# A change to a kernel

A Trainium2 kernel in raw Bass. Each change is traced through the code before it is run; then its result is given, and at the end why.

## The inputs

From the reference program:

~~~python
D_MODEL = 1024
BATCH = 1
SEQ = 256
DEPTH = 1
N_MEM = 256
D_MIX = D_MODEL
HEAD_DIM = 64
NSA_HEADS = 8
NSA_KV_HEADS = 2
NSA_WIDTH = NSA_HEADS * HEAD_DIM
NSA_KV_WIDTH = NSA_KV_HEADS * HEAD_DIM
CONV_WIDTH = D_MIX - NSA_WIDTH
CONV_K = 3
CMP_LEN = 32
CMP_STRIDE = 16
CMP_HIDDEN = 256
SEL_LEN = 64
N_SEL = 16
WINDOW = 512
Q_BLK = 128
ROPE_THETA = 10000.0
XATTN_HEADS = 4
XATTN_HEAD_DIM = D_MODEL // XATTN_HEADS
N_EXPERTS = 32
TOP_K = 4
D_FF = D_MODEL
SWIGLU_LIMIT = 7.0
SWIGLU_ALPHA = 1.702
MOE_BLK = 128
RMS_EPS = 1e-5
NEG_INF = -1e30
FORCED = 1e30
IN_SIZES = (NSA_WIDTH, NSA_KV_WIDTH, NSA_KV_WIDTH, NSA_KV_WIDTH, NSA_KV_WIDTH, NSA_KV_WIDTH, NSA_KV_WIDTH, 3 * NSA_HEADS, CONV_WIDTH, CONV_WIDTH, CONV_WIDTH)
IN_COLS = NSA_WIDTH + 6 * NSA_KV_WIDTH + 3 * NSA_HEADS + 3 * CONV_WIDTH
kernel_name = 'hymba_nsa_shortconv_moe_block'
~~~

The reference program's inputs, by name, type and shape:

~~~text
x: float32 [1, 256, 1024]
mem: float32 [1, 256, 1024]
positions: int32 [1, 256]
g_mix_norm: float32 [1, 1024]
w_mix_in: float32 [1, 1024, 2840]
cmp_pos_k: float32 [1, 32, 64]
cmp_pos_v: float32 [1, 32, 64]
cmp_w1_k: float32 [1, 2048, 256]
cmp_b1_k: float32 [1, 256]
cmp_w2_k: float32 [1, 256, 64]
cmp_w1_v: float32 [1, 2048, 256]
cmp_b1_v: float32 [1, 256]
cmp_w2_v: float32 [1, 256, 64]
conv_w: float32 [1, 3, 512]
g_nsa_out: float32 [1, 512]
g_conv_out: float32 [1, 512]
w_mix_out: float32 [1, 1024, 1024]
g_xattn_norm: float32 [1, 1024]
g_mem_norm: float32 [1, 1024]
w_xq: float32 [1, 1024, 1024]
w_xkv: float32 [1, 1024, 2048]
w_xo: float32 [1, 1024, 1024]
g_moe_norm: float32 [1, 1024]
w_router: float32 [1, 1024, 32]
b_router: float32 [1, 32]
w_gate_up: float32 [1, 32, 1024, 2048]
b_gate_up: float32 [1, 32, 2048]
w_down: float32 [1, 32, 1024, 1024]
b_down: float32 [1, 32, 1024]
g_final: float32 [1024]
~~~

## The kernel

This version passes the check below. Parts that the changes do not touch are left out, as marked.

~~~python
import math
import numpy as np
import concourse.bass as bass
from concourse import mybir
from contextlib import ExitStack
F32 = mybir.dt.float32
F32R = mybir.dt.float32r
BF16 = mybir.dt.bfloat16
I32 = mybir.dt.int32
ALU = mybir.AluOpType
ACT = mybir.ActivationFunctionType
AX = mybir.AxisListType.X
P = 128
BANK = 512
D = 1024
S = 256
T = S // P
KC = D // P
HD = 64
G, J = 2, 4
# ... lines 21 to 24 left out
NCMP, CSTR, CLEN, CHID = 15, 16, 32, 256
MC = CLEN * HD // P
XH, XD = 4, 256
E = 32
FF = 1024
LIM, ALPHA = 7.0, 1.702
SLOTS = 64
ROUNDS = S // SLOTS
RING = 11
# ... lines 34 to 42 left out
R_MIX, R_XA, R_MEM, R_MOE, R_NSA, R_CNV, R_B1, R_CW, R_POS, R_END, R_XG = 0, 8, 16, 24, 32, 36, 40, 44, 56, 88, 88
def links(eng, default):
    count = {}
    def link(ins, sem=None):
        sem = default if sem is None else sem
        key = id(sem)
        count[key] = count.get(key, 0) + 1
        ins.then_inc(sem, 1)
        eng.wait_ge(sem, count[key])
    return link
def trunk(nc, x, mem, positions, g_mix_norm, w_mix_in, cmp_pos_k, cmp_pos_v, cmp_w1_k, cmp_b1_k,
# ... lines 54 to 57 left out
    with ctx:
# ... lines 59 to 71 left out
        XM = sb("XM", [P, 4096])
        MK = sb("MK", [P, 2048 + SMALL])
        convT = sb("convT", [P, CC, S])
        A = sb("A", [P, 8192])
        H = sb("H", [P, T, D])
        XMT = sb("XMT", [P, 4096])
        QK = sb("QK", [P, 4096])
        for part, whole in ((QK_p, QK), (R_p, R), (XM_p, XM), (MK_p, MK), (convT_p, convT), (A_p, A), (H_p, H), (XMT_p, XMT)):
            assert nc.lookup_mloc(part).addr == nc.lookup_mloc(whole).addr
        XS_p, MV_p = XM_p[:, 0:2048], XM_p[:, 2048:4096]
        XS = XM[:, 0:2048].rearrange("p (t n) -> p t n", t=T)
        KT = XM[:, 2048:4096].rearrange("p (k n) -> p k n", k=KC)
        mkf = MK[:, 0:2048]
# ... lines 85 to 88 left out
        ROW_AT = [(R, R_p, kc * ROWC) for kc in range(6)] + [(R, R_p, 22528), (A, A_p, ROWB * ROWC)]
# ... lines 90 to 113 left out
        prm = sb("prm", [P, R_END + KC])
        ones = sb("ones", [P, 1])
        eps = sb("eps", [P, 1])
        ss = sb("ss", [P, 4])
        rst = sb("rst", [P, 4])
# ... lines 119 to 125 left out
        QA, KA = QK[:, 0:2048], QK[:, 2048:4096]
# ... lines 127 to 132 left out
        qT = QA[:, 1024:2048].rearrange("p (j n) -> p j n", j=J)
# ... lines 134 to 179 left out
        UNITS_X, UNITS_V, UNITS, UNITS_O = 3 * KC, 5 * KC, 7 * KC, 9 * KC
# ... lines 181 to 212 left out
        U_FIRST = 2
        U_AT = {0: 6, 1: 3, 2: 5, 3: 4, 4: 4, 5: 4, 6: 4}
        U_AHEAD = 5
        KV_AFTER = {0: 0, 2: 2, 4: 4, 6: 6}
# ... lines 217 to 221 left out
        h_hi = XMT_p[:, 0:2048].rearrange("p (k n) -> p k n", k=KC)
        h_lo = XMT_p[:, 2048:4096].rearrange("p (k n) -> p k n", k=KC)
# ... lines 224 to 230 stand in the diff
        b_raw = convT[:].rearrange("p c n -> p (c n)")[:, 0:BD]
        b_dense = XMT[:, 2048:2048 + 3 * BD // 2].bitcast(BF16).rearrange("p (k n) -> p k n", k=3)
        b_prt = A[0:96, 4096:4096 + BW // 2].bitcast(BF16)
        gcl, ucl, sgm, hmf, orow = (A[:, 5632 + 512 * i:6144 + 512 * i] for i in range(5))
# ... lines 235 to 241 stand in the diff
        xgT = cvf[:, 0:512].rearrange("p (m n) -> p m n", m=KC)
        selT = cvf[:, 512:768]
        selx = cvf[:, 768:896].rearrange("p (t n) -> p t n", t=T)
# ... lines 245 to 249 left out
        bdiff = cvf[0:96, 896:960]
        bsel = cvf[0:96, 960:992].bitcast(BF16)
        lead = cvf[0:96, 992:992 + E]
        rtf = A[:, 7680:8192]
        rank = rtf[:, 0:SLOTS]
        lg = rtf[:, 64:128].rearrange("p (t e) -> p t e", t=T)
        gt = rtf[:, 128:192].rearrange("p (t e) -> p t e", t=T)
        eq = rtf[:, 192:256].rearrange("p (t e) -> p t e", t=T)
        cum = rtf[:, 256:320].rearrange("p (t e) -> p t e", t=T)
        gex = rtf[:, 320:384].rearrange("p (t e) -> p t e", t=T)
        top = rtf[:, 384:400].rearrange("p (t e) -> p t e", t=T)
        need, gsum, gneg = rtf[:, 400:402], rtf[:, 402:404], rtf[:, 404:406]
# ... lines 262 to 267 stand in the diff
        flg = sb("flg", [1, ROUNDS], I32)
        tri = cvf[:, 256:384]
# ... lines 270 to 277 left out
        def bank(i, n=1):
            return ps[:, i * BANK:(i + n) * BANK]
        G_BANK, U_BANK, O_BANK, X_BANK, Y_BANK = 0, 1, 2, 3, 4
# ... lines 281 to 291 left out
        ld_bias, act_part = sem("ld_bias"), sem("act_part")
# ... lines 293 to 295 left out
        pool_moe = sem("pool_moe")
        dve_part = sem("dve_part")
        dve_seq, act_seq = sem("dve_seq"), sem("act_seq")
# ... lines 299 to 319 left out
        pe_two, dve_two, act_two = sem("pe_two"), sem("dve_two"), sem("act_two")
        act_sp, dve_sp = sem("act_sp"), sem("dve_sp")
        act_rt, dve_rt = sem("act_rt"), sem("dve_rt")
        pe_s2, dve_m2, act_e2, dve_sum2 = sem("pe_s2"), sem("dve_m2"), sem("act_e2"), sem("dve_sum2")
        pe_xo, dve_h2 = sem("pe_xo"), sem("dve_h2")
        pe_lg, dve_ng, act_gx, dve_g, pe_cnt, dve_flg = (sem("pe_lg"), sem("dve_ng"), sem("act_gx"), sem("dve_g"),
                                                        sem("pe_cnt"), sem("dve_flg"))
        arrived = [sem(f"arrived{i}") for i in range(RING)]
        freed = sem("freed")
        m_selx, m_selg, m_bsel, m_gath, m_xg = sem("m_selx"), sem("m_selg"), sem("m_bsel"), sem("m_gath"), sem("m_xg")
# ... lines 330 to 332 left out
        m_y, m_xr, m_xT = sem("m_y"), sem("m_xr"), sem("m_xT")
# ... lines 334 to 345 left out
        CNV_GROUP = [(0, 2), (0, 2), (1, 3), (1, 3), (1, 3), (2, 3), (2, 3), (2, 3)]
        TWO = {x: n + 1 for n, x in enumerate([
# ... lines 348 to 353 stand in the diff
        A_EXP, B_EXP = E - 2, E - 1
        G_EXP = A_EXP - 2 * RING
# ... lines 356 to 363 left out
        def ring_slot(k, j):
            return fill_no(k, j) % RING
# ... lines 366 to 374 left out
        with nc.Block() as block:
            @block.sync
            def _(sp):
# ... lines 378 to 422 left out
                def fill(e, j, slot):
                    if j < GU_FILLS:
                        src = w_gate_up[0, e, j * 2 * P:(j + 1) * 2 * P, :].rearrange("o (p c) n -> p (o c n)", c=2)
                    else:
                        f = (j - GU_FILLS) * 4 * P
                        src = w_down[0, e, f:f + 4 * P, :].rearrange("o (p c) n -> p (o c n)", c=4)
                    return sp.dma_start(ring[slot], src)
                def fill_half(n, h):
                    k, j = STREAM[n]
                    c = slice(h, h + 1) if j < GU_FILLS else slice(2 * h, 2 * h + 2)
                    if j < GU_FILLS:
                        src = w_gate_up[0, k:k + 1, j * 2 * P:(j + 1) * 2 * P, :].rearrange("o (p c) n -> p (o c) n", c=2)
                    else:
                        f = (j - GU_FILLS) * 4 * P
                        src = w_down[0, k:k + 1, f:f + 4 * P, :].rearrange("o (p c) n -> p (o c) n", c=4)
# ... lines 438 to 440 left out
                for n, (k, j) in enumerate(STREAM):
                    if n == FILLS * G_EXP + 2:
                        sp.wait_ge(dve_flg, 1)
                        more = sp.value_load(flg[0:1, 1:2], min_val=0, max_val=1)
                        with sp.If(more > 0):
                            with sp.Fori(0, ROUNDS - 1) as r:
                                on = sp.value_load(flg[0:1, bass.ds(r + 1, 1)], min_val=0, max_val=1)
                                with sp.If(on > 0):
                                    with sp.Fori(0, E) as e:
                                        for i in range(FILLS):
                                            sp.wait_ge(g_freed, r * (E * FILLS) + e * FILLS + i + 1)
# ... lines 452 to 457 stand in the diff
                    if n == 5:
                        sp.wait_ge(pe_s2, T)
# ... lines 460 to 474 stand in the diff
                        for h in range(2):
# ... lines 476 to 481 stand in the diff
                        fill_half(n, 0)
# ... lines 483 to 503 left out
            def _(pool):
# ... lines 505 to 544 left out
                link(nc.gpsimd.iota(iot.rearrange("p (s n) -> p s n", s=2), pattern=[[0, 2], [1, SLOTS]], base=0,
                                    channel_multiplier=0, allow_small_or_imprecise_dtypes=True), pool_moe)
# ... lines 547 to 552 left out
                link(nc.gpsimd.iota(rank, pattern=[[1, SLOTS]], base=1, channel_multiplier=0,
                                    allow_small_or_imprecise_dtypes=True), pool_moe)
                link(nc.gpsimd.iota(koff, pattern=[[-SLOTS, ROUNDS]], base=-1, channel_multiplier=0,
                                    allow_small_or_imprecise_dtypes=True), pool_moe)
# ... lines 557 to 562 stand in the diff
                def root(t, src, junk):
                    link(nc.scalar.activation(junk, src, ACT.Square, accum_out=ss[:, t:t + 1]))
                    return nc.scalar.activation(rst[:, t:t + 1], ss[:, t:t + 1], ACT.Sqrt, bias=eps[:], scale=1.0 / D)
# ... lines 566 to 568 left out
                def x_high(b):
# ... lines 570 to 572 left out
                    for a in range(2):
                        c = 2 * b + a
                        nc.scalar.activation(x_hi[:, c, :], bank(3 + 4 * (b % 2))[:, a * S:(a + 1) * S], ACT.Copy,
                                             scale=gmx[:, c:c + 1]).then_inc(act_xhi, 1)
                def row_high(kc):
# ... lines 578 to 580 left out
                    base, _, at = ROW_AT[kc]
# ... lines 582 to 693 left out
                def kv_out(i):
                    q, t = i // T, i % T
                    act.wait_ge(pe_unit, (q + 4) * KC)
                    dst = MV if q < 2 else k_rows
                    nc.scalar.activation(dst[:, t, (q % 2) * BANK:(q % 2 + 1) * BANK], bank(UNIT_BANKS[3 + q][t]), ACT.Copy,
                                         scale=rst[:, 2 + t:3 + t]).then_inc(act_kv, 1)
# ... lines 700 to 737 left out
                def o_high(t):
                    act.wait_ge(pe_pv, t + 1)
                    o = bank(7 if t == 0 else 3).rearrange("p (j n) -> p j n", j=J)
                    for j in range(J):
                        nc.scalar.activation(mix_hi[0][:, j, t * P:(t + 1) * P], o[:, j, :], ACT.Copy,
                                             scale=prm[:, R_NSA + j:R_NSA + j + 1]).then_inc(act_thi, 1)
# ... lines 744 to 749 left out
                for n in range(T * J):
# ... lines 751 to 754 left out
                        pt_out(n - 1)
# ... lines 756 to 761 stand in the diff
                            hidden_exp()
# ... lines 763 to 765 left out
                    if n == 3:
# ... lines 767 to 773 stand in the diff
                        weight_high(i)
                        i += 1
                act.wait_ge(pe_ss, 1)
                nc.scalar.activation(gsr[:, 0:2], bank(3)[:, 0:2], ACT.Sqrt, bias=eps[:], scale=1.0 / CONVW).then_inc(act_sst, 1)
# ... lines 778 to 785 left out
                nc.scalar.activation(gsr[:, 2:4], bank(2)[:, 0:2], ACT.Sqrt, bias=eps[:], scale=1.0 / NSA).then_inc(act_sst, 1)
                def second(what, t, b, dst, scale=None):
                    act.wait_ge(pe_two, TWO[what, t])
                    nc.scalar.activation(dst, bank(b), ACT.Copy, scale=1.0 if scale is None else scale).then_inc(act_two, 1)
                def split_high(what, t, dst):
# ... lines 791 to 802 stand in the diff
                    unit_high(u)
                for t in range(T):
                    act.wait_ge(dve_h1, T + t + 1)
                    root(t, H[:, t, :], sq_junk[t]).then_inc(act_rt, 1)
# ... lines 807 to 810 left out
                act.wait_ge(dve_rt, 1)
# ... lines 812 to 823 left out
                def pv_second(t):
                    act.wait_ge(pe_two, TWO["pv", t])
                    act.wait_ge(dve_sum2, t + 1)
                    for h in (2, 3):
                        ins = nc.scalar.activation(XS[:, t, h * XD:(h + 1) * XD], bank(4 * t + 3)[:, (h - 2) * XD:(h - 1) * XD],
# ... lines 829 to 845 left out
                nc.scalar.copy(b_dense[:, 2, :], b_raw).then_inc(act_part, 1)
                pv_second(1)
                for u in range(UNITS_O + 6, UNITS_O + 8):
                    unit_high(u)
# ... lines 850 to 870 stand in the diff
                    act.wait_ge(freed, FILLS * (k + 1))
                    nc.scalar.copy(orow, bank(O_BANK)).then_inc(m_o, 1)
# ... lines 873 to 876 left out
                with act.If(more > 0):
                    with act.Fori(0, ROUNDS - 1) as r:
                        on = act.value_load(flg[0:1, bass.ds(r + 1, 1)], min_val=0, max_val=1)
                        with act.If(on > 0):
                            with act.Fori(0, E) as e:
                                act.wait_ge(g_gath, r * (2 * E) + e * 2 + 1)
                                nc.scalar.copy(hmf, bank(X_BANK)).then_inc(g_sg, 1)
                                act.wait_ge(g_gcl, r * E + e + 1)
                                nc.scalar.activation(sgm, gcl, ACT.Sigmoid, scale=ALPHA).then_inc(g_sg, 1)
                                act.wait_ge(g_tr, r * E + e + 1)
                                nc.scalar.copy(hmf, bank(O_BANK)).then_inc(g_hT, 1)
                                act.wait_ge(g_freed, r * (E * FILLS) + e * FILLS + FILLS + SPARE)
                                nc.scalar.copy(orow, bank(O_BANK)).then_inc(g_o, 1)
                for k in range(G_EXP, A_EXP):
# ... lines 891 to 897 stand in the diff
                act.wait_ge(m_gcl, B_EXP + 1)
                nc.scalar.activation(sgm, gcl, ACT.Sigmoid, scale=ALPHA).then_inc(m_sg, 1)
                link(nc.scalar.activation(rst[:, 2:3], eps[:], ACT.Sqrt))
                act.wait_ge(m_tr, B_EXP + 1)
                nc.scalar.copy(sgm, bank(X_BANK)).then_inc(m_hT, 1)
                act.wait_ge(freed, DN_A)
                nc.scalar.copy(orow, bank(O_BANK)).then_inc(m_o, 1)
                act.wait_ge(freed, FILLS * E)
                nc.scalar.copy(orow_b, bank(U_BANK)).then_inc(m_o, 1)
# ... lines 907 to 912 left out
            def _(dve):
# ... lines 914 to 931 left out
                def unit_low(u):
                    dve.wait_ge(act_uhi, u + 1)
                    if UNITS <= u < UNITS_O:
                        V.scalar_tensor_tensor(low(u), raw(u), prm[:, R_XA + u % KC:R_XA + u % KC + 1], high(u),
                                               ALU.mult, ALU.subtract).then_inc(dve_ulo, 1)
                    else:
                        V.tensor_tensor(low(u), raw(u), high(u), ALU.subtract).then_inc(dve_ulo, 1)
# ... lines 939 to 1192 left out
                for u in range(UNITS, UNITS + 2):
                    unit_low(u)
                o_low(1)
                for u in range(UNITS + 2, UNITS + 4):
# ... lines 1197 to 1207 stand in the diff
                def reciprocal_root(t, i):
                    dve.wait_ge(act_rt, T * i + t + 1)
                    link(V.reciprocal(rst[:, t:t + 1], rst[:, t:t + 1]), dve_rt)
                def first_half(x, t):
                    return x[:, t, 0:4, :].rearrange("p c n -> p (c n)")
                def split_low(what, t, high, low):
                    for h in range(2):
                        dve.wait_ge(act_sp, SPLIT[what, t] + h + 1)
# ... lines 1216 to 1248 left out
                def pv_first(t):
# ... lines 1250 to 1253 left out
                    V.tensor_tensor(XS[:, t, 0:BANK].rearrange("p (h n) -> p h n", h=2),
                                    bank(4 * t + 2).rearrange("p (h n) -> p h n", h=2),
                                    csm[:, XH * t:XH * t + 2].unsqueeze(2).to_broadcast([P, 2, XD]), ALU.mult
                                    ).then_inc(dve_two, 1)
                first("pT", 0, 0, P2T[:, 0, 0:2].rearrange("p h m n -> p (h m n)"))
                max2(1)
                for u in range(UNITS_O, UNITS_O + 3):
                    unit_low(u)
                pv_first(0)
                first("pT", 1, 4, P2T[:, 1, 0:2].rearrange("p h m n -> p (h m n)"))
# ... lines 1264 to 1284 stand in the diff
                    link(V.tensor_scalar(eq[:, t, :], lg[:, t, :], fourth, None, ALU.is_equal))
                    V.tensor_tensor_scan(cum[:, t, :], eq[:, t, :], zer, -4.0, ALU.add, ALU.add)
                    link(V.tensor_reduce(need[:, t:t + 1], gt[:, t, :], AX, ALU.add, negate=True))
                    link(V.scalar_tensor_tensor(eq[:, t, :], cum[:, t, :], need[:, t:t + 1], eq[:, t, :], ALU.is_le, ALU.mult))
                    link(V.tensor_tensor(gt[:, t, :], gt[:, t, :], eq[:, t, :], ALU.add), dve_g)
                    link(V.tensor_scalar(gneg[:, t:t + 1], top[:, t, 0:1], -1.0, None, ALU.mult), dve_ng)
                token_rows(0, 0)
# ... lines 1292 to 1307 stand in the diff
                                         koff.unsqueeze(2).to_broadcast([P, ROUNDS, E]), ALU.add))
                def build_selx(dst, c):
# ... lines 1310 to 1312 left out
                def build_selg(dst, c, e):
                    for t in range(T):
                        yield V.tensor_scalar(dst[:, t, :], iot, keys[:, t, c], gtab[:, t, e], ALU.is_equal, ALU.mult)
                def xg_out(dst):
                    return V.tensor_tensor(dst, bank(U_BANK).rearrange("p (m n) -> p m n", m=KC),
# ... lines 1318 to 1338 stand in the diff
                    link(ins, m_selg)
                dve.wait_ge(pe_cnt, T + 1)
# ... lines 1341 to 1344 left out
                def expert(k):
# ... lines 1346 to 1350 left out
                    V.scalar_tensor_tensor(ucl, ucl, 1.0, gcl, ALU.add, ALU.mult).then_inc(m_swi, 1)
                    dve.wait_ge(m_swi, 2 * k + 2)
# ... lines 1353 to 1359 stand in the diff
                    if k + 2 < E:
                        for ins in build_selx(selx, col(k + 2)):
                            ins.then_inc(m_selx, 1)
                    if k + 1 < E:
                        for ins in build_selg(selg, col(k + 1), col(k + 1)):
                            ins.then_inc(m_selg, 1)
                        dve.wait_ge(m_bias, k + 1)
                        V.tensor_scalar(bsel, bdiff, float(k + 1), None, ALU.is_equal).then_inc(m_bsel, 1)
# ... lines 1368 to 1402 left out
                def swiglu(k):
# ... lines 1404 to 1407 left out
                    V.scalar_tensor_tensor(ucl, ucl, 1.0, gcl, ALU.add, ALU.mult).then_inc(m_swi, 1)
                    dve.wait_ge(m_swi, 2 * k + 2)
                    dve.wait_ge(m_sg, k + 1)
# ... lines 1411 to 1417 stand in the diff
                dve.wait_ge(m_sgT, A_EXP + 1)
                V.tensor_copy(selT, bank(G_BANK)[:, 0:S]).then_inc(m_sTc, 1)
                for ins in build_selg(selg, col(B_EXP), col(B_EXP)):
                    ins.then_inc(m_selg, 1)
                dve.wait_ge(freed, GU_B)
                swiglu(B_EXP)
                dve.wait_ge(m_sgT, B_EXP + 1)
# ... lines 1425 to 1434 left out
            def _(pe):
                mm = nc.tensor.matmul
                def tr(dst, src):
                    k = src.shape[0]
                    return nc.tensor.transpose(dst, src, ident[0:k, 0:k])
                def keep_warm(n, b=0):
                    for _ in range(n):
                        mm(bank(b)[:, 0:P], ident[:], ident[:], start=True, stop=True)
# ... lines 1443 to 1736 left out
                def eight_transposes(what, t, src):
                    for c in range(KC):
                        last = tr(bank(4 * t + c // 4)[:, (c % 4) * P:(c % 4 + 1) * P], src[:, c * P:(c + 1) * P])
                    last.then_inc(pe_two, 1)
                def ready(what, t):
                    pe.wait_ge(dve_two, EVICT[what, t])
                    pe.wait_ge(act_two, EVICT[what, t])
# ... lines 1744 to 1753 left out
                def half_rows(t, n, chunks=range(KC)):
                    for c in chunks:
# ... lines 1756 to 1762 stand in the diff
                            last.then_inc(pe_unit, 1)
                    return last
# ... lines 1765 to 1770 left out
                query_rows(0, 1).then_inc(pe_two, 1)
# ... lines 1772 to 1794 left out
                def pv2(t):
# ... lines 1796 to 1800 left out
                    last.then_inc(pe_two, 1)
# ... lines 1802 to 1807 left out
                half_rows(0, 0, range(4))
                ready("pv", 1)
# ... lines 1810 to 1853 stand in the diff
                            last = mm(bank(X_BANK)[s * SLOTS:(s + 1) * SLOTS, :], sel[:, t, :], H[:, t, s * BANK:(s + 1) * BANK],
                                      start=(t == 0), stop=(t == 1), skip_group_check=True)
                    return last
                def gather_transposes():
                    rows = hmf.rearrange("p (a n c) -> p a c n", a=2, c=2)
                    for a in range(2):
# ... lines 1860 to 1869 stand in the diff
                        for b, at in ((G_BANK, 0), (U_BANK, FF)):
# ... lines 1871 to 1893 left out
                def scatter(t, selT=selT, orow=orow):
                    for s in range(2):
# ... lines 1896 to 1907 stand in the diff
                    scatter(0)
                    scatter(1).then_inc(m_y, 1)
                def expert(k):
                    pe.wait_ge(m_bsel, k + 1)
# ... lines 1912 to 1920 stand in the diff
                        pe.wait_ge(m_selx, T * (k + 2))
                        gather(selx).then_inc(m_gath, 1)
                    if k == 0:
                        pe.wait_ge(dve_flg, 1)
                    elif k != G_EXP:
                        if k == 1:
# ... lines 1927 to 1933 stand in the diff
                    h_transposes().then_inc(m_tr, 1)
# ... lines 1935 to 1937 left out
                    bias(O_BANK, 2 * FF, bsel).then_inc(m_bias, 1)
                    for i in range(FILLS - GU_FILLS):
                        j = GU_FILLS + i
                        pe.wait_ge(arrived[ring_slot(k, j)], ring_at(k, j))
# ... lines 1942 to 1950 left out
                with pe.If(more > 0):
# ... lines 1952 to 1979 left out
                    mm(bank(G_BANK)[:, 0:P], ident[:], ident[:], start=True, stop=True).then_inc(g_done, 1)
# ... lines 1981 to 1983 left out
                def gate_up_all(k):
# ... lines 1985 to 1991 stand in the diff
                        gate_up(j, xgT, ring[ring_slot(k, j)]).then_inc(freed, 1)
                def down_ready(k, i):
                    j = GU_FILLS + i
                    pe.wait_ge(arrived[ring_slot(k, j)], ring_at(k, j))
                    return ring[ring_slot(k, j)]
# ... lines 1997 to 2003 stand in the diff
                h_transposes().then_inc(m_tr, 1)
# ... lines 2005 to 2007 left out
                bias(O_BANK, 2 * FF, bsel).then_inc(m_bias, 1)
                gate_up_all(B_EXP)
                down(0, down_ready(A_EXP, 0)).then_inc(freed, 1)
                pe.wait_ge(m_h, B_EXP + 1)
                h_transposes(X_BANK).then_inc(m_tr, 1)
# ... lines 2013 to 2048 left out
~~~

## The check

Each version is built for the chip and then run in the instruction-level simulator with its race detector on. The run must end, and the outputs must be finite and agree with the reference within bounds. A version can fail by a data race, a semaphore race, a deadlock, NaN or inf, wrong values, a read of memory that it has not written, or a refusal by the build. The simulator fills memory that was never written with NaN and refuses most reads of bytes that still belong to an earlier tile.

## Change 1, to the kernel above

~~~diff
--- before.py
+++ after.py
@@ -224,7 +224,7 @@
         sq_junk = [QK[:, 2048 + t * D:2048 + (t + 1) * D] for t in range(T)]
         P2T = xtf.rearrange("p (t h m n) -> p t h m n", t=T, h=XH, m=2)
         R_slot = [R[:, f * 4096:(f + 1) * 4096] for f in range(6)]
-        ring = [R_slot[0], R_slot[2], R_slot[1], R_slot[3], A[:, 0:4096], XM[:, :], R_slot[4], QK[:, :], R_slot[5], XMT[:, :],
+        ring = [R_slot[0], R_slot[2], R_slot[3], R_slot[1], A[:, 0:4096], XM[:, :], R_slot[4], QK[:, :], R_slot[5], XMT[:, :],
                 MK[:, MOE_KEEP:MOE_KEEP + 4096]]
         BW = 2 * FF + D
         BD = BW // 4
@@ -235,7 +235,7 @@
         hTm = hmf.rearrange("p (c n) -> p c n", c=4)
         hT_b, selT_b, orow_b = sgm.rearrange("p (c n) -> p c n", c=4), gcl[:, 0:S], hmf
         junk = [A[:, 6144:7168], A[:, 6144:7168]]
-        h2T = A[:, 5632:7680].rearrange("p (k n) -> p k n", k=KC)
+        h2T = XMT[:, 0:2048].rearrange("p (k n) -> p k n", k=KC)
         h2_junk = convT[:].rearrange("p c n -> p (c n)")[:, 384:896].bitcast(BF16)
         early_junk = convT[:].rearrange("p c n -> p (c n)")
         cvf = convT[:].rearrange("p c n -> p (c n)")
@@ -262,6 +262,8 @@
         koff = rtf[:, 408:408 + ROUNDS]
         zer = rtf[:, 416:448]
         b_late = rtf[:, 448:448 + E]
+        lgp = mkf[:, 320:448]
+        rsum = mkf[:, 448:448 + E]
         w_late = cvf[:, 0:KC * E].rearrange("p (k e) -> p k e", k=KC)
         cmx = mkf[0:1, 704:705]
         token = mkf[0:1, 705:705 + SPARE + 1]
@@ -348,6 +350,7 @@
             ("h1T", 0), ("h1T", 1), ("q", 0), ("qT", 0), ("q", 1), ("qT", 1), ("pT", 0), ("pv", 0),
             ("pT", 1), ("oT", 0), ("pv", 1), ("oT", 1), ("h2T", 0), ("h2T", 1), ("h2T", 2)])}
         EVICT = {x: n + 1 for n, x in enumerate(x for x in TWO if x[0] not in ("h1T", "oT"))}
+        EARLY, LATE = 1, 0
         SPLIT = {("h1T", 0): 0, ("h1T", 1): 2, ("oT", 0): 4, ("oT", 1): 6}
         def chunked(w):
             return w.rearrange("(k p) n -> p k n", p=P)
@@ -452,6 +455,8 @@
                                             fill(bass.ds(e, 1), i, spare_slot(i)).then_inc(g_arr[i % SPARE], 16)
                             sp.wait_ge(g_done, 1)
                     if n == 2:
+                        sp.wait_ge(pe_two, TWO["qT", 0])
+                    if n == 3:
                         sp.wait_ge(pe_two, TWO["q", 1])
                         sp.dma_start(b_raw[:, 0:BANK], b_gate_up[0].rearrange("e (q n) -> (e q) n", q=4)).then_inc(ld_bias, 16)
                         sp.dma_start(b_raw[:, BANK:BD], b_down[0].rearrange("e (q n) -> (e q) n", q=4)).then_inc(ld_bias, 16)
@@ -460,15 +465,16 @@
                         fill_half(5, 1)
                         sp.wait_ge(act_part, 2)
                         for part in range(3):
-                            rows = b_prt[part * E:(part + 1) * E, :]
-                            sp.dma_start(rows[:, 0:2 * FF].rearrange("e (q n) -> e q n", q=4), b_dense[:, part, 0:BANK]).then_inc(ld_bias, 16)
-                            sp.dma_start(rows[:, 2 * FF:BW].rearrange("e (q n) -> e q n", q=4), b_dense[:, part, BANK:BD]).then_inc(ld_bias, 16)
+                            sp.dma_start(b_prt[part * E:(part + 1) * E, :].rearrange("e (q n) -> e q n", q=4), b_dense[:, part, :]
+                                         ).then_inc(ld_bias, 16)
+                        sp.wait_ge(pool_moe, 2)
+                        sp.wait_ge(dve_two, EVICT["pv", 1])
+                        sp.wait_ge(act_two, EVICT["pv", 1])
+                        fill(slice(1, 2), 4, ring_slot(1, 4)).then_inc(arrived[ring_slot(1, 4)], 16)
                         sp.wait_ge(pe_two, TWO["oT", 1])
                         fill_half(5, 0)
-                        sp.wait_ge(ld_bias, 16 * (2 + 6))
+                        sp.wait_ge(ld_bias, 16 * (2 + 3))
                         fill_half(9, 1)
-                        sp.wait_ge(pool_moe, 11)
-                        fill(slice(1, 2), 4, ring_slot(1, 4)).then_inc(arrived[ring_slot(1, 4)], 16)
                         for h in range(2):
                             sp.wait_ge(pe_unit, UNITS + 4 * (h + 1))
                             fill_half(6, h)
@@ -476,6 +482,7 @@
                             sp.wait_ge(pe_xo, 3 + h)
                             fill_half(7, h)
                             fill_half(8, h)
+                        sp.wait_ge(pe_lg, 3)
                         fill_half(9, 0)
                     if n in (RING, RING + GU_FILLS):
                         sp.wait_ge(pe_xo, 5 if n == RING else 6)
@@ -557,6 +564,10 @@
                 link(nc.gpsimd.memset(tri, 0.0))
                 link(nc.gpsimd.affine_select(out=tri, in_=tri, compare_op=ALU.is_ge, fill=1.0, base=0,
                                              pattern=[[-1, P]], channel_multiplier=1), pool_moe)
+                link(nc.gpsimd.memset(rsum, 0.0))
+                for j in range(4):
+                    link(nc.gpsimd.affine_select(out=rsum, in_=rsum, compare_op=ALU.not_equal, fill=1.0, base=-E * j,
+                                                 pattern=[[-1, E]], channel_multiplier=1), pool_moe)
             @block.scalar
             def _(act):
                 link = links(act, act_seq)
@@ -756,6 +767,8 @@
                     if n == 1:
                         hidden_out()
                     if n == 4:
+                        kv_out(KV_AFTER[n])
+                        kv_out(KV_AFTER[n] + 1)
                         o_high(0)
                     for i_u in range(U_AT.get(n, 0)):
                         if n == 1 and i_u == 1:
@@ -767,7 +780,7 @@
                         cmp_out()
                     if n == 6:
                         o_square(0)
-                    if n in KV_AFTER:
+                    if n in KV_AFTER and n != 4:
                         kv_out(KV_AFTER[n])
                         kv_out(KV_AFTER[n] + 1)
                     for _ in MIX_AT.get(n, []):
@@ -791,12 +804,6 @@
                     act.wait_ge(pe_two, TWO[what, t])
                     for h in range(2):
                         nc.scalar.copy(dst[:, 4 * h:4 * h + 4, :], bank(4 * t + h).rearrange("p (c n) -> p c n", c=4)).then_inc(act_sp, 1)
-                def second_gain(what, t, row):
-                    act.wait_ge(pe_two, TWO[what, t])
-                    for c in range(4, KC):
-                        ins = nc.scalar.activation(h2T[:, c, t * P:(t + 1) * P], bank(4 * t + 1)[:, (c - 4) * P:(c - 3) * P],
-                                                   ACT.Copy, scale=prm[:, row + c:row + c + 1])
-                    ins.then_inc(act_two, 1)
                 def last_half(x, t):
                     return x[:, t, 4:8, :].rearrange("p c n -> p (c n)")
                 for u in range(UNITS + 4, UNITS + 8):
@@ -850,21 +857,20 @@
                 split_high("oT", 1, o_hi[1])
                 for u in range(UNITS_O + 8, UNITS_O + 16):
                     unit_high(u)
-                for t in range(T):
-                    act.wait_ge(dve_h2, 3 + t)
-                    root(t, H[:, t, :], h2_junk).then_inc(act_rt, 1)
-                    if t == 0:
-                        second_gain("h2T", t, R_MOE)
-                for t in range(T):
-                    act.wait_ge(dve_ng, t + 1)
+                act.wait_ge(dve_h2, 3)
+                root(EARLY, H[:, EARLY, :], h2_junk).then_inc(act_rt, 1)
+                act.wait_ge(pe_lg, 1)
+                nc.scalar.copy(lgp, bank(6)[:, 0:P]).then_inc(act_rt, 1)
+                act.wait_ge(dve_h2, 4)
+                root(LATE, H[:, LATE, :], h2_junk).then_inc(act_rt, 1)
+                for i, t in enumerate((EARLY, LATE)):
+                    act.wait_ge(dve_ng, i + 1)
                     nc.scalar.activation(gex[:, t, :], lg[:, t, :], ACT.Exp, bias=gneg[:, t:t + 1]).then_inc(act_gx, 1)
-                act.wait_ge(m_gath, 1)
-                nc.scalar.copy(hmf, bank(X_BANK)).then_inc(m_xr, 1)
                 def expert(k):
                     act.wait_ge(m_gcl, k + 1)
                     nc.scalar.activation(sgm, gcl, ACT.Sigmoid, scale=ALPHA).then_inc(m_sg, 1)
                     if k + 1 < E:
-                        act.wait_ge(m_gath, k + 2)
+                        act.wait_ge(m_gath, k + 1)
                         nc.scalar.copy(hmf, bank(X_BANK)).then_inc(m_xr, 1)
                     act.wait_ge(m_tr, k + 1)
                     nc.scalar.copy(hmf, bank(O_BANK)).then_inc(m_hT, 1)
@@ -891,7 +897,7 @@
                     expert(k)
                 act.wait_ge(m_gcl, A_EXP + 1)
                 nc.scalar.activation(sgm, gcl, ACT.Sigmoid, scale=ALPHA).then_inc(m_sg, 1)
-                act.wait_ge(m_gath, B_EXP + 1)
+                act.wait_ge(m_gath, B_EXP)
                 nc.scalar.copy(hmf, bank(X_BANK)).then_inc(m_xr, 1)
                 act.wait_ge(m_tr, A_EXP + 1)
                 nc.scalar.copy(hmf, bank(O_BANK)).then_inc(m_hT, 1)
@@ -1197,11 +1203,9 @@
                     unit_low(u)
                 dve.wait_ge(act_sst, 2)
                 link(V.reciprocal(gsr[:, 2:4], gsr[:, 2:4]))
-                def gain_rows(what, t, row, n):
-                    dve.wait_ge(pe_two, TWO[what, t + n])
-                    V.tensor_tensor(h2T[:, 4 * n:4 * n + 4, t * P:(t + 1) * P], bank(4 * t + n).rearrange("p (c n) -> p c n", c=4),
-                                    prm[:, row + 4 * n:row + 4 * n + 4].unsqueeze(2).to_broadcast([P, 4, P]), ALU.mult
-                                    ).then_inc(dve_two, 1)
+                def gain_rows(t, n):
+                    return V.tensor_tensor(h2T[:, 4 * n:4 * n + 4, t * P:(t + 1) * P], bank(4 * t + n).rearrange("p (c n) -> p c n", c=4),
+                                           prm[:, R_MOE + 4 * n:R_MOE + 4 * n + 4].unsqueeze(2).to_broadcast([P, 4, P]), ALU.mult)
                 def first(what, t, b, dst):
                     dve.wait_ge(pe_two, TWO[what, t])
                     V.tensor_copy(dst, bank(b)).then_inc(dve_two, 1)
@@ -1264,21 +1268,18 @@
                 unit_low(UNITS_O + 3)
                 split_low("oT", 0, o_hi[0], o_lo[0])
                 pv_first(1)
-                for u in range(UNITS_O + 4, UNITS_O + 6):
+                for u in range(UNITS_O + 4, UNITS_O + 8):
                     unit_low(u)
                 split_low("oT", 1, o_hi[1], o_lo[1])
-                for u in range(UNITS_O + 6, UNITS_O + 8):
-                    unit_low(u)
                 def token_rows(t, n):
                     if (t, n) == (1, 0):
                         dve.wait_ge(pe_unit, UNITS + KC)
                     else:
-                        dve.wait_ge(pe_xo, 1 + n + 2 * t)
+                        dve.wait_ge(pe_xo, {(0, 0): 1, (1, 1): 2, (0, 1): 4}[t, n])
                     hn = H[:, t, n * BANK:(n + 1) * BANK]
                     link(V.tensor_tensor(hn, hn, bank(4 * t + 2 + n), ALU.add), dve_h2)
-                def top_four(t):
-                    dve.wait_ge(pe_lg, t + 1)
-                    link(V.scalar_tensor_tensor(lg[:, t, :], bank(4 * t + 2)[:, 0:E], rst[:, t:t + 1], b_late, ALU.mult, ALU.add))
+                def top_four(t, logits):
+                    link(V.scalar_tensor_tensor(lg[:, t, :], logits, rst[:, t:t + 1], b_late, ALU.mult, ALU.add))
                     link(V.max(top[:, t, :], lg[:, t, :]))
                     fourth = top[:, t, 3:4]
                     V.tensor_scalar(gt[:, t, :], lg[:, t, :], fourth, None, ALU.is_gt)
@@ -1292,16 +1293,30 @@
                 for u in range(UNITS_O + 8, UNITS_O + 16):
                     unit_low(u)
                 token_rows(1, 0)
+                token_rows(1, 1)
+                dve.wait_ge(pe_two, TWO["h2T", 0])
+                gain_rows(EARLY, 0)
+                gain_rows(EARLY, 1).then_inc(dve_two, 1)
+                dve.wait_ge(pe_two, TWO["h2T", 1])
+                gain_rows(LATE, 0).then_inc(dve_two, 1)
+                dve.wait_ge(act_rt, T + 1)
+                link(V.reciprocal(rst[:, EARLY:EARLY + 1], rst[:, EARLY:EARLY + 1]), dve_rt)
+                dve.wait_ge(pool_moe, 15)
+                dve.wait_ge(pe_lg, 2)
+                top_four(EARLY, bank(6)[:, P:P + E])
+                def places(t, n):
+                    dve.wait_ge(pe_cnt, n)
+                    link(V.scalar_tensor_tensor(cum[:, t, :], bank(3 + 4 * t)[:, 0:E], 1.0, gt[:, t, :], ALU.add, ALU.mult))
+                    link(V.tensor_scalar(selx[:, t, :], rank, cum[:, t, 0:1], rst[:, t:t + 1], ALU.is_equal, ALU.mult), m_selx)
                 token_rows(0, 1)
-                gain_rows("h2T", 0, R_MOE, 0)
-                reciprocal_root(0, 1)
-                gain_rows("h2T", 1, R_MOE, 0)
-                token_rows(1, 1)
-                gain_rows("h2T", 1, R_MOE, 1)
-                dve.wait_ge(pool_moe, 11)
-                top_four(0)
-                reciprocal_root(1, 1)
-                top_four(1)
+                places(EARLY, 1)
+                dve.wait_ge(pe_two, TWO["h2T", 2])
+                gain_rows(LATE, 1).then_inc(dve_two, 1)
+                dve.wait_ge(act_rt, T + 3)
+                link(V.reciprocal(rst[:, LATE:LATE + 1], rst[:, LATE:LATE + 1]), dve_rt)
+                dve.wait_ge(pe_lg, 3)
+                top_four(LATE, bank(2)[:, 0:E])
+                places(LATE, 2)
                 def make_keys(t):
                     link(V.tensor_tensor(keys[:, t, 0:ROW].rearrange("p (r e) -> p r e", r=ROUNDS),
                                          cum[:, t, :].unsqueeze(1).to_broadcast([P, ROUNDS, E]),
@@ -1318,21 +1333,20 @@
                                            prm[:, R_XG:R_XG + KC].unsqueeze(2).to_broadcast([P, KC, SLOTS]), ALU.mult)
                 def col(e):
                     return slice(e, e + 1)
-                for t in range(T):
-                    dve.wait_ge(pe_cnt, t + 1)
-                    link(V.scalar_tensor_tensor(cum[:, t, :], bank(3 + 4 * t)[:, 0:E], 1.0, gt[:, t, :], ALU.add, ALU.mult))
-                    link(V.tensor_scalar(selx[:, t, :], rank, cum[:, t, 0:1], rst[:, t:t + 1], ALU.is_equal, ALU.mult), m_selx)
-                make_keys(0)
-                make_keys(1)
+                link(V.tensor_scalar(bsel, bdiff, 0.0, None, ALU.is_equal), m_bsel)
+                make_keys(EARLY)
+                for a in range(2):
+                    dve.wait_ge(m_xT, a + 1)
+                    c = slice(4 * a, 4 * a + 4)
+                    link(V.tensor_tensor(xgT[:, c, :], bank(6)[:, 4 * a * SLOTS:4 * (a + 1) * SLOTS].rearrange("p (m n) -> p m n", m=4),
+                                         prm[:, R_XG + 4 * a:R_XG + 4 * a + 4].unsqueeze(2).to_broadcast([P, 4, SLOTS]), ALU.mult), m_xg)
+                make_keys(LATE)
                 dve.wait_ge(act_gx, 2)
                 link(V.tensor_tensor(gex, gex, gt, ALU.mult))
                 link(V.tensor_reduce(gsum, gex, AX, ALU.add))
                 link(V.reciprocal(gsum, gsum))
                 for t in range(T):
                     link(V.tensor_scalar(gtab[:, t, :], gex[:, t, :], gsum[:, t:t + 1], None, ALU.mult))
-                link(V.tensor_scalar(bsel, bdiff, 0.0, None, ALU.is_equal), m_bsel)
-                dve.wait_ge(m_xT, 1)
-                link(xg_out(xgT), m_xg)
                 for ins in build_selx(selx, col(1)):
                     link(ins, m_selx)
                 for ins in build_selg(selg, col(0), col(0)):
@@ -1353,7 +1367,7 @@
                     dve.wait_ge(m_sg, k + 1)
                     V.tensor_tensor(ucl, ucl, sgm, ALU.mult).then_inc(m_h, 1)
                     if k + 1 < E:
-                        dve.wait_ge(m_xT, k + 2)
+                        dve.wait_ge(m_xT, k + 3)
                         xg_out(xgT).then_inc(m_xg, 1)
                     dve.wait_ge(m_sgT, k + 1)
                     V.tensor_copy(selT, bank(G_BANK)[:, 0:S]).then_inc(m_sTc, 1)
@@ -1411,7 +1425,7 @@
                     V.tensor_tensor(ucl, ucl, sgm, ALU.mult).then_inc(m_h, 1)
                 dve.wait_ge(freed, GU_A)
                 swiglu(A_EXP)
-                dve.wait_ge(m_xT, B_EXP + 1)
+                dve.wait_ge(m_xT, B_EXP + 2)
                 xg_out(xgT).then_inc(m_xg, 1)
                 dve.wait_ge(m_bias, A_EXP + 1)
                 V.tensor_scalar(bsel, bdiff, float(B_EXP), None, ALU.is_equal).then_inc(m_bsel, 1)
@@ -1756,7 +1770,7 @@
                         u = UNITS_O + n * KC + c
                         if c % 4 == 0:
                             pe.wait_ge(dve_sp, SPLIT["oT", t] + c // 4 + 1)
-                        if t == 0:
+                        if t == n:
                             pe.wait_ge(dve_ulo, u + 1)
                         last = split_mm(bank(4 * t + 2 + n), o_hi[t][:, c, :], o_lo[t][:, c, :], high(u), low(u), c)
                         if (t, n) == (1, 0):
@@ -1810,44 +1824,62 @@
                 eight_transposes("oT", 1, XS[:, 1, :])
                 half_rows(0, 0, range(4, KC)).then_inc(pe_xo, 1)
                 half_rows(1, 0)
-                half_rows(0, 1).then_inc(pe_xo, 1)
+                half_rows(1, 1).then_inc(pe_xo, 1)
                 def router(t, chunks):
                     for kc in chunks:
                         last = mm(bank(4 * t + 2)[:, 0:E], h2T[:, kc, t * P:(t + 1) * P], w_late[:, kc, :],
                                   start=(kc == 0), stop=(kc == KC - 1))
                     return last
+                def router_parts(t):
+                    for kc in range(KC):
+                        j = kc % 4
+                        last = mm(bank(6)[j * E:(j + 1) * E, 0:P], w_late[:, kc, :], h2T[:, kc, t * P:(t + 1) * P],
+                                  start=(kc < 4), stop=(kc >= 4), skip_group_check=True)
+                    return last
                 def four_transposes(n, src):
                     for c in range(4 * n, 4 * n + 4):
-                        last = tr(bank(4 + n)[:, (c % 4) * P:(c % 4 + 1) * P], src[:, c * P:(c + 1) * P])
+                        last = tr(bank(n)[:, (c % 4) * P:(c % 4 + 1) * P], src[:, c * P:(c + 1) * P])
                     last.then_inc(pe_two, 1)
-                half_rows(1, 1, range(4)).then_inc(pe_xo, 1)
-                pe.wait_ge(dve_h2, 3)
-                eight_transposes("h2T", 0, H[:, 0, :])
-                four_transposes(0, H[:, 1, :])
-                half_rows(1, 1, range(4, KC)).then_inc(pe_xo, 1)
-                ready("h2T", 0)
-                pe.wait_ge(pool_moe, 11)
-                router(0, range(4))
                 def y_start(t, cols=range(2)):
                     for n in cols:
                         mm(bank(Y_BANK + 2 * t + n), ident[:], H[:, t, n * BANK:(n + 1) * BANK], start=True, stop=False,
                            skip_group_check=True)
+                half_rows(0, 1, range(2))
+                pe.wait_ge(dve_h2, 3)
+                eight_transposes("h2T", EARLY, H[:, EARLY, :])
+                half_rows(0, 1, range(2, 4)).then_inc(pe_xo, 1)
+                four_transposes(0, H[:, LATE, :])
+                pe.wait_ge(dve_two, EVICT["h2T", 0])
+                pe.wait_ge(pool_moe, 15)
+                router_parts(EARLY).then_inc(pe_lg, 1)
+                half_rows(0, 1, range(4, 6))
+                pe.wait_ge(act_rt, T + 2)
+                mm(bank(6)[:, P:P + E], lgp, rsum, start=True, stop=True, skip_group_check=True).then_inc(pe_lg, 1)
+                half_rows(0, 1, range(6, KC)).then_inc(pe_xo, 1)
+                pe.wait_ge(dve_two, EVICT["h2T", 1])
+                router(LATE, range(4))
+                pe.wait_ge(dve_g, 1)
+                mm(bank(7)[:, 0:E], tri, gt[:, EARLY, :], start=True, stop=True).then_inc(pe_cnt, 1)
                 pe.wait_ge(dve_h2, 4)
-                four_transposes(1, H[:, 1, :])
-                router(0, range(4, KC)).then_inc(pe_lg, 1)
-                pe.wait_ge(dve_two, EVICT["h2T", 1])
-                router(1, range(4))
+                four_transposes(1, H[:, LATE, :])
+                y_start(LATE, range(1))
                 pe.wait_ge(dve_two, EVICT["h2T", 2])
-                router(1, range(4, KC)).then_inc(pe_lg, 1)
-                y_start(0)
-                pe.wait_ge(dve_g, 1)
-                mm(bank(3)[:, 0:E], tri, gt[:, 0, :], start=True, stop=True).then_inc(pe_cnt, 1)
-                mm(bank(7)[:, 0:E], ones[:, 0:1].to_broadcast([P, P]), gt[:, 0, :], start=True, stop=False)
+                router(LATE, range(4, KC)).then_inc(pe_lg, 1)
+                def first_gather(t, chunks):
+                    for m in chunks:
+                        at = (m % 2) * BANK + (m // 4) * 2 * P + (m // 2) % 2
+                        last = mm(bank(6)[:, m * SLOTS:(m + 1) * SLOTS], H[:, t, at:at + 2 * P - 1:2], selx[:, t, :],
+                                  start=(t == EARLY), stop=(t == LATE), skip_group_check=True)
+                    return last
+                pe.wait_ge(m_selx, 1)
+                first_gather(EARLY, range(KC))
+                mm(bank(3)[:, 0:E], ones[:, 0:1].to_broadcast([P, P]), gt[:, EARLY, :], start=True, stop=False)
                 pe.wait_ge(dve_g, 2)
-                mm(bank(7)[:, 0:E], tri, gt[:, 1, :], start=False, stop=True).then_inc(pe_cnt, 1)
+                mm(bank(3)[:, 0:E], tri, gt[:, LATE, :], start=False, stop=True).then_inc(pe_cnt, 1)
                 for t in range(T):
                     last = mm(bank(2)[0:1, E:2 * E], ones[:, 0:1], gt[:, t, :], start=(t == 0), stop=(t == 1))
                 last.then_inc(pe_cnt, 1)
+                y_start(LATE, range(1, 2))
                 def gather(sel):
                     for t in range(T):
                         for s in range(2):
@@ -1860,10 +1892,14 @@
                         for c in range(2):
                             last = tr(bank(U_BANK)[:, (2 * a + c) * P:(2 * a + c + 1) * P], rows[:, a, c, :])
                     return last
+                quarters = b_prt.rearrange("p (q n) -> p q n", q=4)
                 def bias(b, at, which):
                     for s in range(2):
-                        last = mm(bank(b)[s * SLOTS:(s + 1) * SLOTS, :], which, b_prt[:, at + s * BANK:at + (s + 1) * BANK],
-                                  start=True, stop=False, skip_group_check=True)
+                        if at == 2 * FF:
+                            row = quarters[:, 2 * s:2 * s + 2, BANK:BD]
+                        else:
+                            row = quarters[:, 2 * (at // FF) + s, 0:BANK]
+                        last = mm(bank(b)[s * SLOTS:(s + 1) * SLOTS, :], which, row, start=True, stop=False, skip_group_check=True)
                     return last
                 def gate_up(j, xg, w, half=None):
                     for c in range(2):
@@ -1896,12 +1932,10 @@
                         last = mm(bank(Y_BANK + 2 * t + s), selT[s * SLOTS:(s + 1) * SLOTS, t * P:(t + 1) * P],
                                   orow[s * SLOTS:(s + 1) * SLOTS, :], start=False, stop=False, skip_group_check=True)
                     return last
-                keep_warm(2)
                 pe.wait_ge(m_selx, T)
-                gather(selx).then_inc(m_gath, 1)
-                pe.wait_ge(m_xr, 1)
-                gather_transposes().then_inc(m_xT, 1)
-                pe.wait_ge(ld_bias, 16 * (2 + 6))
+                first_gather(LATE, range(4)).then_inc(m_xT, 1)
+                first_gather(LATE, range(4, KC)).then_inc(m_xT, 1)
+                pe.wait_ge(ld_bias, 16 * (2 + 3))
                 def scatter_rows(k):
                     pe.wait_ge(m_o, k)
                     pe.wait_ge(m_sTc, k)
@@ -1912,9 +1946,12 @@
                     if k >= 1:
                         pe.wait_ge(m_sTc, k)
                     bias(G_BANK, 0, bsel)
-                    pe.wait_ge(m_xg, k + 1)
+                    if k >= 1:
+                        pe.wait_ge(m_xg, k + 2)
                     bias(U_BANK, FF, bsel)
                     for j in range(GU_FILLS):
+                        if k == 0 and j < 2:
+                            pe.wait_ge(m_xg, j + 1)
                         pe.wait_ge(arrived[ring_slot(k, j)], ring_at(k, j))
                         gate_up(j, xgT, ring[ring_slot(k, j)], pe_xo if (k, j) == (0, 0) else None).then_inc(freed, 1)
                     if k + 1 < E:
@@ -1927,7 +1964,7 @@
                             y_start(1)
                         scatter_rows(k)
                     if k + 1 < E:
-                        pe.wait_ge(m_xr, k + 2)
+                        pe.wait_ge(m_xr, k + 1)
                         pe.wait_ge(m_swi, 2 * k + 1)
                         gather_transposes().then_inc(m_xT, 1)
                     pe.wait_ge(m_h, k + 1)
@@ -1985,7 +2022,7 @@
                     pe.wait_ge(m_bsel, k + 1)
                     pe.wait_ge(m_sTc, k)
                     bias(G_BANK, 0, bsel)
-                    pe.wait_ge(m_xg, k + 1)
+                    pe.wait_ge(m_xg, k + 2)
                     bias(U_BANK, FF, bsel)
                     for j in range(GU_FILLS):
                         pe.wait_ge(arrived[ring_slot(k, j)], ring_at(k, j))
@@ -1997,7 +2034,7 @@
                 gate_up_all(A_EXP)
                 pe.wait_ge(m_selx, T * (B_EXP + 1))
                 gather(selx).then_inc(m_gath, 1)
-                pe.wait_ge(m_xr, B_EXP + 1)
+                pe.wait_ge(m_xr, B_EXP)
                 pe.wait_ge(m_swi, 2 * A_EXP + 1)
                 gather_transposes().then_inc(m_xT, 1)
                 pe.wait_ge(m_h, A_EXP + 1)
~~~

### Trace

1. Hunks in order.
 - `ring`: slots 2 and 3 swapped between R_slot[1] and R_slot[3].
 - `h2T`: moves from A to `XMT[:, 0:2048]`.
 - `lgp`, `rsum`: new views at mkf columns 320:448 and 448:480. `EARLY, LATE = 1, 0` is added.
 - SP: n == 2 waits on "qT",0; "q",1 and the bias loads move to n == 3. `b_prt` comes from three DMAs instead of six. Fill (1,4) moves earlier. `fill_half(9, 0)` gets `pe_lg` 3.
 - Pool: a memset of `rsum` and four selects, taking pool_moe from 11 to 15.
 - ACT: kv_out moves in trip 4, `second_gain` goes, the tail roots change, a copy to `lgp` is added, and the first `hmf` copy goes.
 - DVE: reordered token rows, gains, top four and places; xg for expert 0 in two halves; m_xT counts shift.
 - PE: half rows are reordered; `router_parts`, the sum matmul and `first_gather` into bank 6 are new; bias rows are read through `quarters`; m_xg and m_xr counts shift.

2. Ring swap. R_slot[3] is now filled at n = 2 after `TWO["qT", 0]`, where it was filled after `TWO["q", 1]`. R_slot[1] goes at n = 3, after "q",1 as before. The last reader of R_slot[3] is in lines left out, so this stays open and carries no verdict.

3. Can the PE and DVE chains lock? PE signals pe_xo 1 after `half_rows(0, 0)`, 2 after `half_rows(1, 1)`, 3 after chunks 2 to 3 of (0,1), and 4 after chunks 6 to 7. DVE maps (0,0) to 1, (1,1) to 2, (0,1) to 4. dve_h2 therefore reads 1 for (0,0), 2 for (1,0), 3 for (1,1), 4 for (0,1). PE waits for 3 before transposing H[:, 1], which is both halves of EARLY. It waits for 4 only before the last four transposes of LATE, after pe_xo 4. There is no cycle.
 With `if t == n`, (0,0) waits for low parts 0 to 7 and (1,1) for 8 to 15, and (0,1) follows it. SP takes pe_xo 3 and 4, by which time chunks 0 to 3 and then 4 to 7 are used up.

4. act_rt: two from the earlier roots, EARLY root 3, `lgp` copy 4, LATE root 5. DVE waits T + 1 = 3 and T + 3 = 5; PE waits T + 2 = 4. These agree. pool_moe: 11 plus four linked selects is 15, which both DVE and PE wait for. `rsum` gets 1 where p - e - 32j = 0, so it sums four 32-row parts.

5. `router_parts`: output is `bank(6)[j * E:(j + 1) * E, 0:P]`. For kc = 0..3 start is true, and each j is a separate 32-partition quadrant. For kc = 4..7 start is false and the same quadrant's bits are set. Does one start erase another's sum? No, because the Trainium skill (PSUM page) gives the zero region as the bank times the quadrants written. ACT copies after pe_lg 1. The sum matmul into columns 128:160 waits for act_rt 4, so the bank is not shared in time. `lgp` as stationary [128, 128] with `rsum` [128, 32] is a fitting shape. Its start covers a closed group.

6. PSUM banks around it. Tile-EARLY transposes use banks 4 and 5 and are evicted by DVE (EVICT h2T,0) before `y_start(LATE, range(1))` writes bank 4. LATE transposes use banks 0 and 1. `token_rows(1, 1)` read bank 7 before tri writes it. Bank 3 is rewritten after dve_h2 4. These close.

7. `first_gather`. `m_selx` 1 arrives after `places(EARLY)`, so DVE's read of bank 6 at P:P+E is finished. Feature order: at = (m % 2) * 512 + (m // 4) * 256 + (m // 2) % 2, step 2. For m = 7, at = 769 and the slice ends at 1024, within H. This equals the `rows` order of `gather_transposes`, where s = m % 2, a = m // 4, c = (m // 2) % 2.
 The lhsT has 128 columns, so every matmul writes partitions 0 to 127, all four quadrants, at columns m * 64 : m * 64 + 64.

8. What do the written bits look like across the eight groups? The call `first_gather(EARLY, range(KC))` issues m = 0..7, each with `start=(t == EARLY)` true. By the same PSUM page, a start clears bits over the whole 2 KiB bank in the quadrants written, not only over its own columns.
 - m = 0: bits set on columns 0:64.
 - m = 1: all cleared, then 64:128 set. The bits of 0:64 are gone, though the data stay.
 - m = 4: only 256:320 set.
 - m = 7: only 448:512 set.
 Then `first_gather(LATE, range(4))` and `range(4, KC)` issue start = false. For m = 0..6 the bit is clear, so the product replaces the EARLY partial. Only m = 7 adds.

9. Does anything between restore the bits or save the partials? The intervening PE work writes banks 2, 3 and 5 (`ones`, `tri`, the counts, `y_start`). `keep_warm(2)` is removed and used bank 0. Nothing writes bank 6 and no copy of it is taken. `skip_group_check=True` also turns off the group check here, so no refusal is indicated.

10. Contrast with step 5 and with `gather`: there each start goes to a different partition range (s * SLOTS, two quadrants each), so the clears do not meet. In `first_gather` all eight groups share all quadrants, which the PSUM page warns against.

11. Effect. The expert 0 slots of tokens 128 to 255 have one-hot columns only in selx[:, 1]. For those slots the LATE product is a finite zero. `xgT` then holds zero for chunks 0..6 and correct data only for chunk 7. DVE multiplies by the gain and expert 0's gate and up projections use it. `scatter` adds the resulting rows to the output of those tokens. With 4 of 32 experts per token, around a dozen tokens of that tile should take expert 0. Everything stays finite.

12. Remaining counts. m_xT: 2 at the start, then k + 3 in `expert(k)`, and B_EXP + 2 in the tail. m_xg: 2, then k + 2. m_gath and m_xr: one fewer, and the waits are k + 1 and B_EXP. The halves of xg match `if k == 0 and j < 2` with m_xg 1 and 2. `quarters` matches the new `b_prt` layout: gate at quarters 0 and 1, up at 2 and 3, down at BANK:BD of each. ld_bias 16 * 5 counts two loads and three stores.
 `fill_half(9, 0)` overwrites `h2T` only after pe_lg 3, the last router matmul. What else lived in XMT 0:2048 and mkf 320:480, and the value of MOE_KEEP, are in lines left out.

13. Weighing. No printed line gives a race, lock or unwritten read. The bit clearing in bank 6 happens on every schedule, because matmuls complete in issue order, and it is lost data without an error. The forecast is finite wrong values in the MoE output, coming from expert 0's gathered rows.

Verdict before the run: it gives wrong values (chance of passing: 4 in 100).

### Result

The version failed with a data race.

~~~text
RaceCondition: Single-core race (core 0)
WRITE(convT) without proper synchronization with prior op WRITE(convT) which is Activation instruction #282, but this WRITE is only synchronized with Activation instructions through #281.
Prior Instruction I-1310 : ACT Activation wait:S[dve_h2]>=4 out=[dt.bfloat16@convT_set+768:[[2048, 128], [1, 1024]], dt.float32@ss_set:[[4, 128], [1, 1]]] in=[dt.float32@H_set:[[2048, 128], [1, 1024]], 0, 1, 0] func=ActivationFunctionType.Square  update:S[act_seq]++1
Current Instruction I-2392 : DVE TensorScalarPtr wait:S[dve_seq]>=70 out=[dt.float32@convT_set+832:[[1024, 128], [1, 64]]] in=[dt.float32@A_set+7680:[[8192, 128], [1, 64]], dt.float32@A_set+7968:[[8192, 128], [1, 1]], dt.float32@rst_set+1:[[4, 128], [1, 1]]] op0=AluOpType.is_equal reverse0=False op1=AluOpType.mult reverse1=False apply_transpose=False is_tensor_scalar_addr=False is_scalar_tensor_tensor=False is_tensor_tensor_scan=False negate_second_output=False  update:S[m_selx]++1
  F
~~~

## Trying a fix

I-1310 is the Square in `root(LATE, H[:, LATE, :], h2_junk)`, whose bf16 output at 768, 1024 long, covers fp32 columns 384:896 of `convT`. I-2392 is the `selx[:, EARLY, :]` write in `places(EARLY, 1)`, fp32 columns 832:896. `token_rows(0, 1)` raises dve_h2 to 4 just before `places(EARLY, 1)`, whose act_rt wait covered only the EARLY root, so the two writes are unordered. The new early `places` set this off. The message is cut at a final F. The LATE junk needs other storage: a DVE wait for act_rt 5 would delay the early selection, while `sgm` became free when `h2T` left A. Separately, step 8's repeated starts in bank 6 lose EARLY partial sums; one start must cover the bank.

~~~diff
--- before.py
+++ after.py
@@ -863,5 +863,5 @@
                 nc.scalar.copy(lgp, bank(6)[:, 0:P]).then_inc(act_rt, 1)
                 act.wait_ge(dve_h2, 4)
-                root(LATE, H[:, LATE, :], h2_junk).then_inc(act_rt, 1)
+                root(LATE, H[:, LATE, :], sgm.bitcast(BF16)).then_inc(act_rt, 1)
                 for i, t in enumerate((EARLY, LATE)):
                     act.wait_ge(dve_ng, i + 1)
@@ -1870,7 +1870,8 @@
                         at = (m % 2) * BANK + (m // 4) * 2 * P + (m // 2) % 2
                         last = mm(bank(6)[:, m * SLOTS:(m + 1) * SLOTS], H[:, t, at:at + 2 * P - 1:2], selx[:, t, :],
-                                  start=(t == EARLY), stop=(t == LATE), skip_group_check=True)
+                                  start=False, stop=(t == LATE), skip_group_check=True)
                     return last
                 pe.wait_ge(m_selx, 1)
+                mm(bank(6), ident[:], zer[:, 0:1].to_broadcast([P, BANK]), start=True, stop=False, skip_group_check=True)
                 first_gather(EARLY, range(KC))
                 mm(bank(3)[:, 0:E], ones[:, 0:1].to_broadcast([P, P]), gt[:, EARLY, :], start=True, stop=False)
~~~

The LATE Square leaves `convT`, and `sgm` is next written by ACT after the root's linked wait. A zero product with one start covers all 512 columns of bank 6, so every EARLY and LATE gather adds to a defined value. No semaphore count moves. `zer` must be ready by pool_moe 15, which is likely because the scan needs it as zeros. Left-out users of `sgm`, XMT or mkf and the broadcast operand remain risks, but success is more likely. Chance of passing: 76 in 100.

The patched version failed with a data race.

~~~text
PsumBankConflict: PSUM bank conflict (core 0): DVE READ(ps) and the earlier PE WRITE(ps) both use PSUM bank 6, partitions 0-31, and nothing orders them: the earlier instruction is PE instruction #1176 and engine DVE is only synchronized with PE instructions through #1172. Two engines may not access one 2048-byte PSUM bank within the same 32-partition quadrant at the same time, reads included and whether or not their bytes overlap (here partitions 0-127 on PE and 0-127 on DVE): the bank is one single-ported RAM per partition and the hardware does not arbitrate. On trn2 the NEFF runs to completion and NRT reports TRAINIUM_NC_ERROR_TYPE_PSUM_COLLISION (NRT_EXEC_COMPLETED_WITH_ERR, code 1004), a colliding read can return corrupted data and a colliding Activation or DVE write is mostly dropped; measured for every pairing of a PE write, an Activation read or write and a DVE read or write in one block, clean across quadrants and across banks. Order the two with a semaphore wait, or put them on different banks. (neuron-cc's scheduler fences such pairs, in a pass concourse does not run; Tile 
~~~

### A second try, on top of the first

The `convT` race is gone; the run shows nothing yet about the summed values. A second fault that it hid now shows in PSUM bank 6. `first_gather(LATE, range(4))` raises m_xT to 1, and the DVE then reads the first half for `xgT`, while PE goes on with `first_gather(LATE, range(4, KC))` into the same bank and quadrants. The DVE is synchronized through PE #1172; #1176 is four matmuls later, which fits those four chunks. The message is cut after "Tile". The change's two-half handover set this off. Delaying m_xT would serialize the halves, so chunks 4 to 7 need another bank. Bank 7 serves: `places(EARLY, 1)` has read its count before m_selx 1, and the next printed writer, `y_start(1)`, follows the xg reads.

~~~diff
--- before.py
+++ after.py
@@ -1339,5 +1339,5 @@
                     dve.wait_ge(m_xT, a + 1)
                     c = slice(4 * a, 4 * a + 4)
-                    link(V.tensor_tensor(xgT[:, c, :], bank(6)[:, 4 * a * SLOTS:4 * (a + 1) * SLOTS].rearrange("p (m n) -> p m n", m=4),
+                    link(V.tensor_tensor(xgT[:, c, :], bank(6 + a)[:, 0:4 * SLOTS].rearrange("p (m n) -> p m n", m=4),
                                          prm[:, R_XG + 4 * a:R_XG + 4 * a + 4].unsqueeze(2).to_broadcast([P, 4, SLOTS]), ALU.mult), m_xg)
                 make_keys(LATE)
@@ -1869,9 +1869,11 @@
                     for m in chunks:
                         at = (m % 2) * BANK + (m // 4) * 2 * P + (m // 2) % 2
-                        last = mm(bank(6)[:, m * SLOTS:(m + 1) * SLOTS], H[:, t, at:at + 2 * P - 1:2], selx[:, t, :],
+                        last = mm(bank(6 + m // 4)[:, (m % 4) * SLOTS:(m % 4 + 1) * SLOTS], H[:, t, at:at + 2 * P - 1:2], selx[:, t, :],
                                   start=False, stop=(t == LATE), skip_group_check=True)
                     return last
                 pe.wait_ge(m_selx, 1)
-                mm(bank(6), ident[:], zer[:, 0:1].to_broadcast([P, BANK]), start=True, stop=False, skip_group_check=True)
+                for b in (6, 7):
+                    mm(bank(b)[:, 0:4 * SLOTS], ident[:], zer[:, 0:1].to_broadcast([P, 4 * SLOTS]), start=True, stop=False,
+                       skip_group_check=True)
                 first_gather(EARLY, range(KC))
                 mm(bank(3)[:, 0:E], ones[:, 0:1].to_broadcast([P, P]), gt[:, EARLY, :], start=True, stop=False)
~~~

The DVE reads bank 6 while PE fills bank 7, and reads bank 7 only after m_xT 2. Each bank gets one zero start over the 256 columns that its gathers use, so the partial sums stay. The column arithmetic matches on both sides, and no count changes. Left-out lines could use bank 7 before the read, and a later race or a value error may still be hidden; with every printed neighbour ordered, passing is likelier than not. Chance of passing: 80 in 100.

The patched version passed the check.

The pass bears out both separations: the junk in `sgm` and the halves in banks 6 and 7. No run isolated the zero starts, and nothing was run on a chip. The patch cures the faults and keeps both overlaps, at the price of two added zero matmuls. "one start must cover the bank" is too strong: a start on the first group alone of each bank would do, since cleared bits make the other groups overwrite. That `zer` holds zeros was inferred, as its write is left out.

## Why change 1 failed

The deciding rule, from the message and the code: two engines' writes to the same bytes need a wait between them. In the passing kernel `reciprocal_root(1, 1)` waited for act_rt 4, both roots, before any `selx` write. The wait for T + 3 now comes after `places(EARLY, 1)`. DVE's knowledge of ACT at that point reaches it through pe_lg 2, from PE's wait for the `lgp` copy.

The second fault has its own rule, from the PSUM page of the Trainium skill: two engines may not use one bank in one quadrant at the same time, even on disjoint columns. Before the change, m_xT 1 followed the last transpose, so nothing was still being written to the bank that DVE read.

A chip would be exposed too: engines run unsynchronised, and a late Square could leave junk in the one-hot columns that `first_gather` reads. Corruption by this race on silicon is possible; it was not run.

The trace in hindsight. Step 4 stopped short. Its act_rt counts of 3, 4, 5 are right and do agree, but it did not place each root's junk write against DVE's new order, though the `h2_junk` and `selx` slices are printed.

Step 13's "No printed line gives a race" is false twice: the change's own run showed the race on `convT`, and the run of the first patch showed the collision in bank 6. Step 12 checked only the counts of m_xT, not what PE still writes after the first of them.

Steps 8 to 10 are right about the code and the skill's zero region: eight starts in one bank lose the EARLY partials of m = 0..6. Both failing runs stopped at a race, so no run showed this loss; the patched version has one start per bank. Ranking it first ignored a race met sooner. Step 11's "around a dozen" should be 128 * 4 / 32 = 16 on average.

To carry over. When a change lets one token tile run ahead of the other, list every discarded output (the junk of an accumulating activation) by address, and check that each write the other engine now makes earlier still has a wait covering it. When a result is handed over in halves, check that the second half is not still being written to the PSUM bank and quadrants from which the first is read.
